# A change to a kernel

A Trainium2 kernel in raw Bass. Each change is traced through the code before it is run; then its result is given, and at the end why.

## The inputs

From the reference program:

~~~python
D_MODEL = 1024
BATCH = 1
SEQ = 256
DEPTH = 1
N_HEADS = 16
N_KV_GROUPS = 4
HEADS_PER_GROUP = N_HEADS // N_KV_GROUPS
D_QK = 96
D_V = 64
CMP_BLOCK = 32
CMP_STRIDE = 16
CMP_HIDDEN = 256
SLC_BLOCK = 64
SLC_TOPN = 16
SLC_QUERY_BLOCK = 64
WINDOW = 512
WIN_QUERY_BLOCK = 128
ATTN_SCALE = D_QK ** -0.5
FORCE_BONUS = 1e6
N_BUCKETS = 32
MAX_DISTANCE = 128
CONV_CHANNELS = D_MODEL
CONV_WIDTH = 31
PEER_HEADS = 8
PEER_NKEYS = 128
PEER_EXPERTS = PEER_NKEYS * PEER_NKEYS
PEER_DQ = 256
PEER_TOPK = 16
PEER_TOKEN_BLOCK = 128
Q_COLS = N_HEADS * D_QK
K_COLS = N_KV_GROUPS * D_QK
V_COLS = N_KV_GROUPS * D_V
NSA_GATE_COLS = 3 * N_HEADS
GLU_COLS = 2 * CONV_CHANNELS
MERGE_COLS = 2 * D_MODEL
IN_SPLITS = (Q_COLS, K_COLS, K_COLS, K_COLS, V_COLS, V_COLS, V_COLS, NSA_GATE_COLS, GLU_COLS, MERGE_COLS)
IN_COLS = sum(IN_SPLITS)
NORM_EPS = 1e-6
NEG_INF = -1e30
kernel_name = 'hybrid_nsa_conformer_peer_block'
~~~

The reference program's inputs, by name, type and shape:

~~~text
x: float32 [1, 256, 1024]
c: float32 [1, 1024]
w_ada: float32 [1, 1024, 6144]
b_ada: float32 [1, 6144]
g_pre_mix: float32 [1, 1024]
g_post_mix: float32 [1, 1024]
g_pre_ffn: float32 [1, 1024]
g_post_ffn: float32 [1, 1024]
rel_table: float32 [32, 16]
w_in: float32 [1, 1024, 7600]
cmp_w1k: float32 [1, 3072, 256]
cmp_w2k: float32 [1, 256, 96]
cmp_pos_k: float32 [1, 32, 96]
cmp_w1v: float32 [1, 2048, 256]
cmp_w2v: float32 [1, 256, 64]
cmp_pos_v: float32 [1, 32, 64]
w_attn_out: float32 [1, 1024, 1024]
conv_w: float32 [1, 31, 1, 1024]
conv_b: float32 [1, 1024]
conv_ln_g: float32 [1, 1024]
conv_ln_b: float32 [1, 1024]
w_conv_out: float32 [1, 1024, 1024]
w_out: float32 [1, 1024, 1024]
peer_wq: float32 [1, 1024, 2048]
peer_subkeys: float32 [1, 8, 2, 128, 128]
peer_u: float32 [1, 16384, 1024]
peer_v: float32 [1, 16384, 1024]
~~~

## The kernel

This version passes the check below. Parts that the changes do not touch are left out, as marked.

~~~python
from contextlib import ExitStack
import numpy as np
import concourse.bass as bass
from concourse import mybir
F32 = mybir.dt.float32
I32 = mybir.dt.int32
U32 = mybir.dt.uint32
ALU = mybir.AluOpType
ACT = mybir.ActivationFunctionType
AX = mybir.AxisListType.X
P = 128
D = 1024
DT = D // P
SEQ = 256
TT = SEQ // P
# ... lines 16 to 28 left out
BUCKETS = 32
MAXDIST = 128
TAPS = 31
PADT = TAPS - 1
PH = 8
NK = 128
TOPK = 16
NE = PH * TOPK
REV = 2 * SEQ - 1
COPIES = 16
EPS = 1e-6
NEG = -1e30
RING = 8
ROUND = 8
CH = 4
CPT = NE // CH
HU = 1
SEG = HU * TOPK // CH
UNITS = TT * CPT // SEG
CO_FIRST = 2
CO_UNITS = [(j, ks) for j in range(CO_FIRST, DT)
            for ks in ((range(0, 4), range(4, 8)) if j % 3 == 1 else (range(0, 3), range(3, 6), range(6, 8)))]
CO_END = {n: j for n, (j, ks) in enumerate(CO_UNITS) if DT - 1 in ks}
T_GLU, T_MERGE, T_QUAD, T_VC, T_V, T_CO, T_AO, T_OUT, T_WQ, TILES = 0, 16, 32, 53, 55, 63, 71, 79, 87, 103
BLK = P - DQK
EVACS = [1] * T_QUAD + [2] * (T_VC - T_QUAD) + [4] * (T_V - T_VC)
T_REV, T_W1 = 28, T_V
SOON, SLOTS, LATE = 12, 16, 84
ATTN_FREE, MERGED_FREE, OUT_FREE = 2, 6, 8
STEPS = [(m, (0,)) for m in range(6)]
for _m in (0, 2, 4):
    STEPS += [(_m, (1,)), (_m + 1, (1,)), (_m + 6, (0, 1)), (_m + 7, (0, 1))]
STEPS += [(m, (0, 1)) for m in range(12, 2 * PH)]
# ... lines 62 to 68 stand in the diff
NCOLS = C_CW + TAPS * DT
VHALF = (2 * GROUPS * DV + 3 * HEADS) // 2
def row_places():
    order, place, before, seen = list(range(SOON)), [], [], {}
    for n in range(TT * NE):
        if n == LATE:
            order = list(range(SOON, SLOTS)) + order
        s = order.pop(0)
        order.append(s)
        place.append(s)
        before.append(seen.get(s, (0, -1)))
        seen[s] = (before[n][0] + 1, n)
    return place, before
PLACE, BEFORE = row_places()
WQ_PLACES = (RING + DT, RING + DT + 1, 6, 7, RING + DT + 2, RING + DT + 3)
def tile_places():
    place, turn, prior, last = [], [], [], {}
    for n in range(TILES):
        m = n - T_WQ
        s = n % RING if n < T_OUT else RING + n - T_OUT if m < 0 else WQ_PLACES[m % 6]
        place.append(s)
        prior.append(last.get(s, -1))
        turn.append(turn[prior[n]] + 1 if s in last else 1)
        last[s] = n
    return place, turn, prior
SLOT, TURN, PRIOR = tile_places()
def used(n):
    return n + 1 if n < T_WQ else T_WQ + 1 + WQ_ORDER.index(n - T_WQ)
OUT_BANK = (2, 6)
MERGE_BANK = [4, 0, 1, 5] + [4, 5] * 2
MERGE_BANK_BEFORE = [max((q for q in range(n) if MERGE_BANK[q] == MERGE_BANK[n]), default=-1)
                     for n in range(TT * DT // 2)]
def landed(n):
    return 16 * (BEFORE[n][0] + 1)
def shares_of(c):
    return [(s, s + 1) for s in range(CH)] if c >= TT * CPT - LAST else [(0, CH)]
def shares_done(c):
    return c + (CH - 1) * max(0, c - (TT * CPT - LAST))
# ... lines 107 to 113 left out
    def link(self, ins):
        self.eng.wait_ge(self.sem, self.add(ins))
    def enter(self, i, per):
        self.base, self.per = self.n + self.k, per
        self.n, self.k = self.base + i * per, 0
    def leave(self, times):
        assert self.k == self.per, self.k
        self.n, self.k = self.base + self.per * times, 0
def build(nc, a, out):
    ctx = ExitStack()
    with ctx:
        def sb(name, shape, dt=F32):
            return ctx.enter_context(nc.sbuf_tensor(name, shape, dt))
        def sem(name):
            return ctx.enter_context(nc.semaphore(name))
        ring = sb("ring", [P, RING, D])
        arena = sb("arena", [P, 12, D])
        front = arena[:, 0:4, :].rearrange("p a b -> p (a b)")
        upad_ = front[:, 0:DT * (PADT + SEQ)]
        vcf = front[:, DT * (PADT + SEQ):DT * (PADT + SEQ) + GROUPS * SEQ]
        vcT = vcf.rearrange("p (g t) -> p g t", g=GROUPS)
        adaw = arena[:, 4:12, :]
        w1 = arena[:, 4:12, :].rearrange("p a b -> p (a b)").rearrange("p (l n) -> p l n", n=HID)
        x = sb("x", [P, TT, D])
        hT = sb("hT", [P, DT, SEQ])
        qk = sb("qk", [P, HEADS * SEQ + GROUPS * 3 * SEQ])
        qf = qk[:, 0:HEADS * SEQ]
        qT = qf.rearrange("p (h t) -> p h t", t=SEQ)
        kT_ = qk[:, HEADS * SEQ:]
        kT = kT_.rearrange("p (g b t) -> p g b t", g=GROUPS, b=3)
        subk = kT_[:, D:D + 2 * PH * NK].rearrange("p (m k) -> p m k", k=NK)
        V = sb("V", [P, TT, 2 * GROUPS * DV])
        gates = sb("gates", [P, TT, 3, HEADS])
        upad = upad_.rearrange("p (j t) -> p j t", j=DT)
        y = sb("y", [P, DT, SEQ])
        yf = y[:, :, :].rearrange("p a b -> p (a b)")
        scratch = [front[:, 2304:2304 + D], yf[:, 0:D]]
        sworks = [v[:, 0:256].rearrange("p (m k) -> p m k", k=NK) for v in scratch]
        cands = [v[:, 256:512].rearrange("p (h c) -> p h c", h=HU) for v in scratch]
        cworks = [v[:, 0:256].rearrange("p (h c) -> p h c", h=HU) for v in scratch]
        onehs = [v[:, 512:512 + 2 * TOPK * TOPK].rearrange("p (u e c) -> p u e c", u=2, c=TOPK) for v in scratch]
        sig = sb("sig", [P, 2 * DT, SEQ])
        first_ada = [adaw[:, s, :] for s in range(8)] + [sig[:, 4 * s:4 * s + 4, :].rearrange("p a b -> p (a b)") for s in range(4)]
        first_ada += [arena[:, s, :] for s in range(4)]
        h2 = sig[:, 8:16, :].rearrange("p a b -> p (a b)").rearrange("p (t d) -> p t d", t=TT)
        tb = arena[:, 8:12, :].rearrange("p a b -> p (a b)").rearrange("p (h t) -> p h t", h=HEADS)
        sc = sb("sc", [P, 4096])
        rows = [sc[:, 2 * D:3 * D], sc[:, 3 * D:4 * D], sig[:, 12:16, :].rearrange("p a b -> p (a b)"),
                V[:, :, :].rearrange("p a b -> p (a b)")]
        query = qT[:, 0:4, :]
        h2T = qT[:, 4:12, :]
        xs = sc[:, 0:2048].rearrange("p (t d) -> p t d", t=TT)
        ohr = sc[0:BUCKETS + 1, 2048:2560]
        cact = sc[:, 3072:4096]
        kcA, kcB, vcAB = (sc[:, 1024 * i:1024 * i + 1024] for i in range(3))
        ssb = sc[:, :].rearrange("p (t m k) -> p t m k", t=TT, k=NK)
        pair = sb("pair", [P, 2 * D])
        S = pair[:, :].rearrange("p (u b t) -> p u b t", u=4, b=2)
        revsb = pair[0:HEADS, 0:512]
        junk = sc[:, 0:1024]
        tmp = pair[:, D:2 * D]
        squares = [junk, yf[:, 0:D]]
        PT = arena[:, 4:8, :].rearrange("p a b -> p (a b)").rearrange("p (u k t) -> p u k t", u=2, t=512)
        scaled = [sc[:, 1024:2048], sc[:, 1024:2048]]
        spare = sb("spare", [P, 2 * D])
        PcT = spare[:, 1024:2048].rearrange("p (u t) -> p u t", u=2)
        htok = spare[0:NCG, 0:512].rearrange("p (u n) -> p u n", u=2)
        tbc = spare[:, 512:512 + TT * HEADS * NCMP].rearrange("p (t h n) -> p t h n", t=TT, h=HEADS)
        rowat = [qk[:, 3 * D:5 * D], pair[:, :]]
        rowat += [ring[:, 2 * i:2 * i + 2, :].rearrange("p a b -> p (a b)") for i in range(3)]
        rowat += [hT[:, :, :].rearrange("p a b -> p (a b)")]
        rowat += [arena[:, 2 * i:2 * i + 2, :].rearrange("p a b -> p (a b)") for i in range(6)]
        rowat += [ring[:, 6:8, :].rearrange("p a b -> p (a b)"), spare[:, :], qk[:, 5 * D:7 * D], qk[:, 0:2 * D]]
        tile_at = [ring[:, i, :] for i in range(RING)]
        tile_at += [arena[:, i, :] for i in (8, 9, 10, 11, 4, 5, 6, 7)]
        tile_at += [spare[:, 0:D], spare[:, D:2 * D],
                    V[:, :, :].rearrange("p a b -> p (a b)"), yf[:, D:2 * D]]
        cols = sb("cols", [P, NCOLS])
        mod = sb("mod", [P, 48])
        modst = sb("modst", [P, 8])
        pre = sb("pre", [P, 2 * DT])
        scale1 = sb("scale1", [P, DT])
# ... lines 196 to 218 left out
        iota16 = sb("iota16", [P, TOPK])
# ... lines 220 to 226 left out
        EU = SEG * CH
        v16 = sb("v16", [P, 2 * HU, TOPK])
        i16 = sb("i16", [P, 2 * HU, TOPK], U32)
        i16f = sb("i16f", [P, 2 * HU, TOPK])
        t16 = sb("t16", [P, HU, TOPK])
        p16 = sb("p16", [P, EU], U32)
        block8 = sb("block8", [P, 64])
        pa = sb("pa", [P, 2, TOPK], U32)
        paf = sb("paf", [P, 2, TOPK])
        e12 = sb("e12", [P, 2, TOPK])
        idx = sb("idx", [P, TT * CPT, CH], I32)
        wgt = sb("wgt", [P, TT * CPT, CH])
        wsum = sb("wsum", [P, HU])
        dot = sb("dot", [P, DEEP, CH])
        gl = sb("gl", [P, DEEP, CH])
        cf = sb("cf", [P, DEEP, CH])
        diag = sig[:, 0:8, :].rearrange("p a b -> p (a b)").rearrange("p (u s c) -> p u s c", u=DEEP, s=CH)
# ... lines 244 to 253 left out
        ring_used, ada_used = sem("ring_used"), sem("ada_used")
# ... lines 255 to 270 left out
        v_chain, v_xs, v_hT, v_y, v_pos, v_sq, v_yn, v_zb = (
            sem(n) for n in ("v_chain", "v_xs", "v_hT", "v_y", "v_pos", "v_sq", "v_yn", "v_zb"))
# ... lines 273 to 293 left out
        def _(sp):
# ... lines 295 to 307 left out
            def load(n):
                if PRIOR[n] >= 0:
                    sp.wait_ge(ring_used, used(PRIOR[n]))
# ... lines 311 to 314 left out
                if n == T_WQ + 5:
                    sp.wait_ge(ring_used, T_WQ)
# ... lines 317 to 337 left out
        def _(g):
# ... lines 339 to 341 left out
            nc.gpsimd.memset(ones[:, :], 1.0 / D).then_inc(g_const, 1)
# ... lines 343 to 345 left out
            nc.gpsimd.iota(iota16[:, :], pattern=[[1, TOPK]], base=0, channel_multiplier=0,
# ... lines 347 to 379 left out
            for n in range(TT * NE):
                c, e = divmod(n, CH)
                if n == 0:
                    g.wait_ge(v_first, 1)
                elif n == 8:
                    g.wait_ge(v_idx, 1)
                elif n % (SEG * CH) == 0:
                    g.wait_ge(v_idx, n // (SEG * CH) + 1)
                if n == ATTN_FREE:
                    g.wait_ge(ring_used, T_OUT)
                if n == MERGED_FREE:
                    g.wait_ge(v_m, TT * DT // 2)
                if n == OUT_FREE:
                    g.wait_ge(ring_used, T_WQ)
                if n == LATE:
                    g.wait_ge(ring_used, TILES)
                    g.wait_ge(p_sc, len(STEPS))
# ... lines 397 to 404 left out
        def _(pe):
# ... lines 406 to 414 left out
            def column_tile(bank, tile, src, ready=None, count=lambda k: k + 1):
# ... lines 416 to 422 left out
                last.then_inc(ring_used, 1)
# ... lines 424 to 428 left out
            for k in range(DT):
# ... lines 430 to 434 left out
                last.then_inc(ring_used, 1)
# ... lines 436 to 440 left out
            def token_tile(k, tile, src, banks, width):
# ... lines 442 to 447 left out
                last.then_inc(ring_used, 1)
# ... lines 449 to 552 left out
            def attention_out_half(t, j):
# ... lines 554 to 562 left out
                last.then_inc(ring_used if t else p_ao, 1)
            def conv_pieces(n):
                j, ks = CO_UNITS[n] if n < len(CO_UNITS) else (DT, ())
                for k in ks:
# ... lines 567 to 571 left out
                    if k == DT - 1:
                        last.then_inc(ring_used, 1)
# ... lines 574 to 599 left out
            def out_part(t, k):
                tile = T_OUT + k
                pe.wait_ge(v_m, (t * DT + k) // 2 + 1)
                if t == 0:
                    pe.wait_ge(ring_in[SLOT[tile]], 16 * TURN[tile])
                for hf in range(2):
                    last = mm(pb[:, OUT_BANK[t] + hf, :], y[:, k, t * P:(t + 1) * P],
                              tile_at[SLOT[tile]][:, hf * 512:(hf + 1) * 512], start=(k == 0), stop=(k == DT - 1))
                return last
# ... lines 609 to 615 left out
            def expert_chunk(c):
                t, i = divmod(c, CPT)
                for e in range(CH):
                    n = c * CH + e
                    pe.wait_ge(row_in[PLACE[n]], landed(n))
                    pe.wait_ge(a_dg, n + 1)
                    for hf in range(2):
                        last = mm(pb[:, 4 + 2 * t + hf, :], diag[:, c % DEEP, e, :],
                                  rowat[PLACE[n]][:, D + hf * 512:D + (hf + 1) * 512],
                                  start=(i == 0 and e == 0), stop=False, skip_group_check=True)
                    last.then_inc(p_row_used, 1)
            def subkey_scores(i):
                m, ts = STEPS[i]
                pe.wait_ge(a_q, i + 1)
                if i >= 2:
                    pe.wait_ge(a_s, i - 1)
                for t in ts:
                    last = mm(pb[:, 2 + i % 2, t * NK:(t + 1) * NK], query[:, i % 4, t * P:(t + 1) * P],
                              subk[:, m, :], start=True, stop=True)
                last.then_inc(p_sc, 1)
            def query_columns(i):
                m, ts = STEPS[i]
                if i >= 2:
                    pe.wait_ge(a_q, i - 1)
                if len(ts) == TT:
                    column_tile(i % 2, T_WQ + m, h2T)
                    return
                pe.wait_ge(ring_in[SLOT[T_WQ + m]], 16 * TURN[T_WQ + m])
                for k in range(DT):
                    if k % 4 == 0:
                        pe.wait_ge(a_h2T, 2 * ts[0] + k // 4 + 1)
                    last = mm(pb[:, i % 2, 0:P], tile_at[SLOT[T_WQ + m]][:, k * P:(k + 1) * P],
                              h2T[:, k, ts[0] * P:(ts[0] + 1) * P], start=(k == 0), stop=(k == DT - 1))
                last.then_inc(ring_used if ts[0] else p_q, 1)
            pe.wait_ge(a_pt, NU)
            for k in range(DT):
                last = out_part(0, k)
            last.then_inc(p_out, 1)
            pe.wait_ge(a_o, 2 * GROUPS * TT)
            for j in range(4):
                attention_out_half(1, j)
            h2_transposes(0)
            pe.wait_ge(sub_in, 16)
            query_columns(0)
            query_columns(1)
            subkey_scores(0)
# ... lines 662 to 689 stand in the diff
            act.wait_ge(s_c, 16)
            fn(cact, cact, ACT.Silu).then_inc(a_c, 1)
            act.wait_ge(g_const, 4)
            fn(turned[:, :], eps[:, :], ACT.Sqrt).then_inc(a_turn, 1)
            act.wait_ge(s_x, 16)
            fn(xs[:, 0, :], x[:, 0, :], ACT.Square, accum_out=ss[:, 0:1]).then_inc(a_ss, 1)
            act.wait_ge(a_ss, TT)
            fn(std[:, 0:TT], ss[:, 0:TT], ACT.Sqrt, scale=1.0 / D, bias=eps[:, :]).then_inc(a_std, 1)
            for b in range(4):
                act.wait_ge(p_xT, b + 1)
                fn(y[:, 2 * b:2 * b + 2, :], pb[:, 4 + b, :].rearrange("p (a t) -> p a t", a=2),
                   ACT.Copy).then_inc(a_xh, 1)
            def evac(n, dst, func):
                act.wait_ge(ring_used, max(n + 1, ROUND))
                fn(dst, pb[:, n if n < ROUND else n % 4, 0:SEQ], func).then_inc(a_evac, 1)
            for n in range(T_MERGE):
                j = n // 2
                if n % 2 == 0:
                    evac(n, upad[:, j, PADT:PADT + SEQ], ACT.Copy)
                else:
                    evac(n, y[:, j, :], ACT.Sigmoid)
                if n == 13:
                    act.wait_ge(p_rev, 1)
                    fn(revsb, pb[0:HEADS, 4, :], ACT.Copy, scale=1.0 / SCALE).then_inc(a_rev, 1)
            for n in range(T_MERGE, T_QUAD):
                evac(n, sig[:, n - T_MERGE, :], ACT.Sigmoid)
            def head_columns(quad, i):
                if quad < GROUPS:
                    return qT[:, quad * REP + i, :]
                return kT[:, i, quad - GROUPS, :]
            for n in range(T_QUAD, T_VC):
                quad, i = divmod(n - T_QUAD, 3)
                act.wait_ge(ring_used, n + 1)
                fn(head_columns(quad, i)[0:DQK, :], pb[0:DQK, n % 4, 0:SEQ], ACT.Copy).then_inc(a_evac, 1)
                fn(head_columns(quad, 3)[i * BLK:(i + 1) * BLK, :], pb[DQK:P, n % 4, 0:SEQ], ACT.Copy).then_inc(a_evac, 1)
            for n in range(T_VC, T_V):
                act.wait_ge(ring_used, n + 1)
# ... lines 727 to 732 left out
            act.wait_ge(ring_used, T_CO)
# ... lines 734 to 798 left out
            def out_norm(t):
                if t:
                    act.wait_ge(ring_used, T_WQ)
# ... lines 802 to 806 left out
                fn(std[:, 2 + t:3 + t], ss[:, 2 + t:3 + t], ACT.Sqrt, scale=1.0 / D, bias=eps[:, :]).then_inc(a_std, 1)
            def ffn_norm(t):
# ... lines 809 to 811 left out
                fn(std[:, 4 + t:5 + t], ss[:, 4 + t:5 + t], ACT.Sqrt, scale=1.0 / D, bias=eps[:, :]).then_inc(a_std, 1)
# ... lines 813 to 819 left out
                fn(wgt[:, SEG * k:SEG * (k + 1), :], wgt[:, SEG * k:SEG * (k + 1), :], ACT.Exp).then_inc(a_wexp, 1)
            def gelu_next():
                fn(turned[:, :], eps[:, :], ACT.Gelu_apprx_tanh).then_inc(a_turn, 1)
            def coefficients(c):
                b = c % DEEP
                if c >= DEEP:
                    act.wait_ge(p_row_used, (c - DEEP + 1) * CH)
                for f, (lo, hi) in enumerate(shares_of(c)):
                    act.wait_ge(v_dot, c * CH + hi)
                    fn(gl[:, b, lo:hi], dot[:, b, lo:hi], ACT.Gelu_apprx_tanh).then_inc(a_gl, 1)
                    act.wait_ge(v_cf, shares_done(c) + f + 1)
                    for s in range(lo, hi):
                        fn(diag[:, b, s, :], ident[:, :], ACT.Copy, scale=cf[:, b, s:s + 1]).then_inc(a_dg, 1)
            def score_out(i):
                m, ts = STEPS[i]
                act.wait_ge(p_sc, i + 1)
                fn(ssb[:, ts[0]:ts[-1] + 1, m, :],
                   pb[:, 2 + i % 2, ts[0] * NK:(ts[-1] + 1) * NK].rearrange("p (t k) -> p t k", k=NK),
                   ACT.Copy).then_inc(a_s, 1)
            def query_out(i):
                m, ts = STEPS[i]
                if ts == (0,):
                    act.wait_ge(p_q, i + 1)
                else:
                    act.wait_ge(ring_used, used(T_WQ + m))
                fn(query[:, i % 4, ts[0] * P:(ts[-1] + 1) * P], pb[:, i % 2, 0:len(ts) * P], ACT.Copy).then_inc(a_q, 1)
            out_norm(0)
            ffn_norm(0)
            h2_out(0)
            query_out(0)
            query_out(1)
            score_out(0)
# ... lines 852 to 874 stand in the diff
                   accum_out=ss[:, 6 + t:7 + t]).then_inc(a_ss, 1)
                act.wait_ge(a_ss, 3 * TT + t + 1)
                fn(std[:, 6 + t:7 + t], ss[:, 6 + t:7 + t], ACT.Sqrt, scale=1.0 / D, bias=eps[:, :]).then_inc(a_std, 1)
            for c in range(1, TT * CPT):
                coefficients(c)
# ... lines 880 to 889 stand in the diff
            fn(turned[:, :], eps[:, :], ACT.Sqrt).then_inc(a_turn, 1)
            finish_tile(1)
        @block.vector
        def _(dve):
            V_ = nc.vector
            ch = Chain(dve, v_chain)
            def ada_part(i, landed, n, w=adaw):
                for s in range(8):
                    dve.wait_ge(landed[s], n * 16 + 16)
                    V_.tensor_tensor_reduce(out=w[:, s, :], in0=w[:, s, :], in1=cact, scale=1.0, scalar=0.0,
                                            op0=ALU.mult, op1=ALU.add, accum_out=modst[:, s:s + 1]
                                            ).then_inc(ada_used, 1)
                dve.wait_ge(ada_used, i * 8 + 8)
                ch.link(V_.tensor_tensor(mod[:, bass.ds(i * 8, 8)], modst[:, :], cols[:, bass.ds(i * 8 + C_BADA, 8)], ALU.add))
            dve.wait_ge(s_x, 16)
            V_.tensor_tensor_reduce(out=xs[:, 1, :], in0=x[:, 1, :], in1=x[:, 1, :], scale=1.0, scalar=0.0,
                                    op0=ALU.mult, op1=ALU.add, accum_out=ss[:, 1:2]).then_inc(a_ss, 1)
            dve.wait_ge(a_std, 1)
            ch.link(V_.reciprocal(rstd[:, 0:TT], std[:, 0:TT]))
            for t in range(TT):
                V_.tensor_scalar(xs[:, t, :], x[:, t, :], rstd[:, t:t + 1], None, ALU.mult).then_inc(v_xs, 1)
            dve.wait_ge(s_cols, 16)
            ch.link(V_.tensor_scalar(scale1[:, :], cols[:, C_BADA + DT:C_BADA + 2 * DT], 1.0, None, ALU.add))
            dve.wait_ge(a_c, 1)
            for k in range(DT):
                for half in range(2):
                    w = first_ada[2 * k + half]
                    dve.wait_ge(ada_in[half * DT + k], 16)
                    V_.tensor_tensor_reduce(out=w, in0=w, in1=cact, scale=1.0, scalar=0.0,
                                            op0=ALU.mult, op1=ALU.add, accum_out=pre[:, half * DT + k:half * DT + k + 1]
                                            ).then_inc(ada_used, 1)
                dve.wait_ge(ada_used, 2 * k + 2)
# ... lines 922 to 929 left out
            with dve.Fori(0, 2) as r:
# ... lines 931 to 937 left out
                for k in range(TAPS):
                    for jj in range(4):
# ... lines 940 to 950 left out
                        elif jj == 3:
# ... lines 952 to 991 left out
            def conv_merged(j):
                dve.wait_ge(ring_used, T_CO + j + 1)
# ... lines 994 to 1058 left out
            def merged(q):
                t, js = q // (DT // 2), slice(2 * (q % (DT // 2)), 2 * (q % (DT // 2)) + 2)
                if t:
                    dve.wait_ge(ring_used, T_AO + js.stop)
# ... lines 1063 to 1073 left out
                dve.wait_ge(a_ss, TT + 2 * t + 1)
                V_.tensor_tensor(scaled[t], pb[:, OUT_BANK[t]:OUT_BANK[t] + 2, :].rearrange("p a b -> p (a b)"), rows[0],
                                 ALU.mult).then_inc(v_sc, 1)
                dve.wait_ge(v_sc, 2 * t + 1)
                dve.wait_ge(a_std, 2 * t + 2)
                ch.link(V_.reciprocal(rstd[:, 2 + t:3 + t], std[:, 2 + t:3 + t]))
                V_.scalar_tensor_tensor(out=x[:, t, :], in0=scaled[t], scalar=rstd[:, 2 + t:3 + t], in1=x[:, t, :],
                                        op0=ALU.mult, op1=ALU.add).then_inc(v_x2, 1)
                dve.wait_ge(v_x2, t + 1)
                V_.tensor_tensor(scaled[t], x[:, t, :], rows[1], ALU.mult).then_inc(v_sc, 1)
                dve.wait_ge(v_sc, 2 * t + 2)
                dve.wait_ge(a_std, 2 * t + 3)
                ch.link(V_.reciprocal(rstd[:, 4 + t:5 + t], std[:, 4 + t:5 + t]))
                V_.scalar_tensor_tensor(out=h2[:, t, :], in0=scaled[t], scalar=rstd[:, 4 + t:5 + t], in1=rows[2],
                                        op0=ALU.mult, op1=ALU.add).then_inc(v_h2, 1)
                dve.wait_ge(v_h2, t + 1)
            dve.wait_ge(rows_in, 48)
            token_norms(0)
            merged(DT // 2)
            merged(DT // 2 + 1)
            def top16(n_rows, src, work, vals, idxs):
                for m in range(n_rows):
                    n = ch.add(V_.max(vals(m)[:, 0:8], src(m)))
                dve.wait_ge(v_chain, n)
                for m in range(n_rows):
                    ch.add(V_.max_index(idxs(m)[:, 0:8], vals(m)[:, 0:8], src(m)))
                    n = ch.add(V_.match_replace(work(m), vals(m)[:, 0:8], src(m), -3.0e38))
                dve.wait_ge(v_chain, n)
                for m in range(n_rows):
                    n = ch.add(V_.max(vals(m)[:, 8:16], work(m)))
                dve.wait_ge(v_chain, n)
                for m in range(n_rows):
                    n = ch.add(V_.max_index(idxs(m)[:, 8:16], vals(m)[:, 8:16], work(m)))
# ... lines 1107 to 1113 stand in the diff
                    top16(2 * HU, lambda m: ssb[:, t, 2 * HU * q + m, :], lambda m: swork[:, m, :],
                          lambda m: v16[:, m, :], lambda m: i16[:, m, :])
                if part == 1:
                    ch.add(V_.tensor_copy(i16f[:, :, :], i16[:, :, :]))
                    for h in range(HU):
                        n = ch.add(V_.tensor_tensor(cand[:, h, :].rearrange("p (a b) -> p a b", a=TOPK),
                                                    pair[:, h, 0, :].unsqueeze(2).broadcast_to((P, TOPK, TOPK)),
                                                    pair[:, h, 1, :].unsqueeze(1).broadcast_to((P, TOPK, TOPK)), ALU.add))
                    dve.wait_ge(v_chain, n)
                    top16(HU, lambda h: cand[:, h, :], lambda h: cwork[:, h, :], lambda h: t16[:, h, :],
                          lambda h: p16[:, h * TOPK:(h + 1) * TOPK])
                if part == 2:
                    ch.add(V_.tensor_single_scalar(pa[:, 0, :], p16[:, :], 4, ALU.logical_shift_right))
                    ch.link(V_.tensor_single_scalar(pa[:, 1, :], p16[:, :], TOPK - 1, ALU.bitwise_and))
                    ch.link(V_.tensor_copy(paf[:, :, :], pa[:, :, :]))
                    ch.link(V_.tensor_tensor(oneh, iota16[:, :].unsqueeze(1).unsqueeze(1).broadcast_to((P, 2, TOPK, TOPK)),
                                             paf[:, :, :].unsqueeze(3).broadcast_to((P, 2, TOPK, TOPK)), ALU.is_equal))
                    ch.link(V_.tensor_tensor(oneh, oneh, i16f[:, :, :].unsqueeze(2).broadcast_to((P, 2, TOPK, TOPK)),
                                             ALU.mult))
                    ch.link(V_.tensor_reduce(e12[:, :, :], oneh, AX, ALU.add))
                    V_.scalar_tensor_tensor(out=idx[:, SEG * k:SEG * (k + 1), :].rearrange("p a b -> p (a b)"),
                                            in0=e12[:, 0, :], scalar=float(NK), in1=e12[:, 1, :],
                                            op0=ALU.mult, op1=ALU.add).then_inc(v_idx, 1)
                    V_.tensor_tensor(weights(k), t16[:, :, :], t16[:, :, 0:1].broadcast_to((P, HU, TOPK)),
                                     ALU.subtract).then_inc(v_wsub, 1)
                    dve.wait_ge(v_wsub, k + 1)
            def weights(k):
                return wgt[:, SEG * k:SEG * (k + 1), :].rearrange("p a b -> p (a b)").rearrange(
                    "p (h k) -> p h k", h=HU)
            def softmax_sum(k):
                w = weights(k)
                dve.wait_ge(a_wexp, k + 1)
# ... lines 1146 to 1158 stand in the diff
                                                scalar=0.0, op0=ALU.mult, op1=ALU.add,
                                                accum_out=dot[:, c % DEEP, s:s + 1]).then_inc(v_dot, 1)
                    dve.wait_ge(a_gl, shares_done(c) + f + 1)
                    V_.tensor_tensor(cf[:, c % DEEP, lo:hi], gl[:, c % DEEP, lo:hi], wgt[:, c, lo:hi],
                                     ALU.mult).then_inc(v_cf, 1)
            sub = cands[0][:, 0, :].rearrange("p (a b) -> p a b", a=TOPK)[:, 0:8, 0:8]
            eights = onehs[0][:, :, 0:8, 0:8]
            def decode(lo, shift, mask, one, n, width):
                ps = slice(lo, lo + n)
                ch.add(V_.tensor_single_scalar(pa[:, 0, ps], p16[:, ps], shift, ALU.logical_shift_right))
                ch.link(V_.tensor_single_scalar(pa[:, 1, ps], p16[:, ps], mask, ALU.bitwise_and))
                ch.link(V_.tensor_copy(paf[:, :, ps], pa[:, :, ps]))
                ch.link(V_.tensor_tensor(one, iota16[:, 0:width].unsqueeze(1).unsqueeze(1).broadcast_to((P, 2, n, width)),
                                         paf[:, :, ps].unsqueeze(3).broadcast_to((P, 2, n, width)), ALU.is_equal))
                ch.link(V_.tensor_tensor(one, one, i16f[:, :, 0:width].unsqueeze(2).broadcast_to((P, 2, n, width)),
                                         ALU.mult))
                ch.link(V_.tensor_reduce(e12[:, :, ps], one, AX, ALU.add))
                V_.scalar_tensor_tensor(out=idx[:, 0:SEG, :].rearrange("p a b -> p (a b)")[:, ps],
                                        in0=e12[:, 0, ps], scalar=float(NK), in1=e12[:, 1, ps],
                                        op0=ALU.mult, op1=ALU.add).then_inc(v_idx if lo else v_first, 1)
            def first_unit():
                dve.wait_ge(a_s, max(SCORED[0][0:2 * HU]))
                for m in range(2):
                    n = ch.add(V_.max(v16[:, m, 0:8], ssb[:, 0, m, :]))
                dve.wait_ge(v_chain, n)
                n = ch.add(V_.tensor_tensor(sub, v16[:, 0, 0:8].unsqueeze(2).broadcast_to((P, 8, 8)),
                                            v16[:, 1, 0:8].unsqueeze(1).broadcast_to((P, 8, 8)), ALU.add))
                for m in range(2):
                    k = ch.add(V_.max_index(i16[:, m, 0:8], v16[:, m, 0:8], ssb[:, 0, m, :]))
                dve.wait_ge(v_chain, n)
                ch.link(V_.tensor_copy(block8[:, :].rearrange("p (a b) -> p a b", a=8), sub))
                ch.link(V_.max(t16[:, 0, 0:8], block8[:, :]))
                ch.add(V_.max_index(p16[:, 0:8], t16[:, 0, 0:8], block8[:, :]))
# ... lines 1192 to 1195 left out
                for m in range(2):
                    k = ch.add(V_.match_replace(sworks[0][:, m, :], v16[:, m, 0:8], ssb[:, 0, m, :], -3.0e38))
                dve.wait_ge(v_chain, k)
                for m in range(2):
                    k = ch.add(V_.max(v16[:, m, 8:16], sworks[0][:, m, :]))
                dve.wait_ge(v_chain, k)
                for m in range(2):
                    k = ch.add(V_.max_index(i16[:, m, 8:16], v16[:, m, 8:16], sworks[0][:, m, :]))
                whole = cands[0][:, 0, :].rearrange("p (a b) -> p a b", a=TOPK)
                ch.link(V_.tensor_tensor(whole, v16[:, 0, :].unsqueeze(2).broadcast_to((P, TOPK, TOPK)),
                                        v16[:, 1, :].unsqueeze(1).broadcast_to((P, TOPK, TOPK)), ALU.add))
                ch.link(V_.tensor_copy(i16f[:, :, 8:16], i16[:, :, 8:16]))
                ch.link(V_.tensor_copy(sub, block8[:, :].rearrange("p (a b) -> p a b", a=8)))
                ch.link(V_.max(t16[:, 0, 8:16], cands[0][:, 0, :]))
                ch.link(V_.max_index(p16[:, 8:16], t16[:, 0, 8:16], cands[0][:, 0, :]))
                decode(8, 4, TOPK - 1, onehs[0][:, :, 0:8, :], 8, TOPK)
                V_.tensor_tensor(weights(0), t16[:, :, :], t16[:, :, 0:1].broadcast_to((P, HU, TOPK)),
                                 ALU.subtract).then_inc(v_wsub, 1)
                dve.wait_ge(v_wsub, 1)
                dve.wait_ge(v_idx, 1)
            dve.wait_ge(g_const, 4)
            def finish_tile(t):
                dve.wait_ge(rows_in, 64)
                dve.wait_ge(a_ss, 3 * TT + t + 1)
                ch.link(V_.tensor_tensor(scaled[1], pb[:, 4 + 2 * t:6 + 2 * t, :].rearrange("p a b -> p (a b)"),
                                         rows[3], ALU.mult))
                dve.wait_ge(a_std, 6 + t)
                ch.link(V_.reciprocal(rstd[:, 6 + t:7 + t], std[:, 6 + t:7 + t]))
                for hf in range(2):
                    cs = slice(hf * 512, (hf + 1) * 512)
                    V_.scalar_tensor_tensor(out=x[:, t, cs], in0=scaled[1][:, cs], scalar=rstd[:, 6 + t:7 + t],
                                            in1=x[:, t, cs], op0=ALU.mult, op1=ALU.add).then_inc(v_out, 1)
                dve.wait_ge(v_out, 2 * (t + 1))
# ... lines 1229 to 1249 stand in the diff
            finish_tile(1)
def bucket(dist):
    exact = BUCKETS // 2
    nf = np.maximum(dist, 1).astype(np.float32)
    big = exact + (np.log(nf / np.float32(exact)) / np.float32(np.log(MAXDIST / exact)) * np.float32(BUCKETS - exact)).astype(np.int32)
    b = np.where(dist < exact, dist, np.minimum(big, BUCKETS - 1))
    return np.where(dist < 0, BUCKETS, b)
def onehot(dist):
    return (bucket(dist)[None] == np.arange(BUCKETS + 1).reshape((-1,) + (1,) * dist.ndim)).astype(np.float32)
def column_tiles(w, width):
    n = w.shape[1] // width
    t = np.zeros((n, P, DT, P), w.dtype)
    t[:, :, :, 0:width] = w.reshape(DT, P, n, width).transpose(2, 1, 0, 3)
    return t.reshape(n, P, D)
def rows128(v):
    return np.concatenate([v, np.zeros((P - v.shape[0],) + v.shape[1:], v.dtype)], axis=0)
def kernel(**inputs):
    import concourse.bacc as _bacc
    from concourse.bass_utils import run_bass_kernel_spmd as _run
    f = {n: np.ascontiguousarray(v) for n, v in inputs.items()}
    w_in = f["w_in"][0]
    sizes = [HEADS * DQK] + [GROUPS * DQK] * 3 + [GROUPS * DV] * 3 + [3 * HEADS, 2 * D, 2 * D]
    at = np.cumsum([0] + sizes)
    q, kc, ks, kw, vc, vs, vw, gn, glu, gm = (w_in[:, at[i]:at[i + 1]] for i in range(10))
    glu_t = column_tiles(glu, P)
    heads = [v[:, i * DQK:(i + 1) * DQK] for v, n in ((q, HEADS), (kc, GROUPS), (ks, GROUPS), (kw, GROUPS)) for i in range(n)]
    quads = [c for o in range(0, len(heads), 4) for i in range(3)
             for c in (heads[o + i], heads[o + 3][:, i * BLK:(i + 1) * BLK])]
    vtile = np.zeros((DT, P, D), w_in.dtype)
    vtile[:, :, 0:256] = vs.reshape(DT, P, 256)
    vtile[:, :, 256:512] = vw.reshape(DT, P, 256)
    vtile[:, :, 512:560] = gn.reshape(DT, P, 48)
    glu_t = glu_t.reshape(2, DT, P, D).transpose(1, 0, 2, 3).reshape(2 * DT, P, D)
    slabs = glu_t[0:8].reshape(8, P, DT, P).transpose(2, 1, 0, 3).reshape(DT, P, D)
    stream = [slabs, glu_t[8:], column_tiles(gm, P)]
    stream += [column_tiles(np.concatenate(quads, axis=1), P), column_tiles(vc, P)]
    stream += [vtile, column_tiles(f["w_conv_out"][0], P), column_tiles(f["w_attn_out"][0], P),
               f["w_out"][0].reshape(DT, P, D), column_tiles(f["peer_wq"][0], P)]
# ... lines 1288 to 1293 left out
    arrays = {
        "x": f["x"][0], "c": f["c"][0],
        "w_ada": f["w_ada"][0].T.reshape(48, P, D),
# ... lines 1297 to 1306 left out
        "subkeys": f["peer_subkeys"][0].reshape(2 * PH, NK, P).transpose(2, 0, 1),
# ... lines 1308 to 1315 left out
    o = nc.dram_tensor("out_y", (SEQ, D), F32, kind="ExternalOutput").ap()
    build(nc, aps, o)
    r = _run(nc, [feed], core_ids=[0])
    return r.results[0]["out_y"].reshape(1, SEQ, D)
~~~

## The check

Each version is built for the chip and then run in the instruction-level simulator with its race detector on. The run must end, and the outputs must be finite and agree with the reference within bounds. A version can fail by a data race, a semaphore race, a deadlock, NaN or inf, wrong values, a read of memory that it has not written, or a refusal by the build. The simulator fills memory that was never written with NaN and refuses most reads of bytes that still belong to an earlier tile.

## Change 1, to the kernel above

~~~diff
--- before.py
+++ after.py
@@ -62,7 +62,6 @@
 SCORED = [[1 + min(i for i, (mm, ts) in enumerate(STEPS) if mm == m and t in ts) for m in range(2 * PH)]
           for t in range(TT)]
 WQ_ORDER = [m for m, ts in STEPS if TT - 1 in ts]
-EARLY = 7
 DEEP = 4
 LAST = 3
 C_BADA, C_GPM, C_GOM, C_GPF, C_GOF, C_CB, C_LG, C_LB, C_CW = 0, 48, 56, 64, 72, 80, 88, 96, 104
@@ -662,28 +661,28 @@
             subkey_scores(1)
             for j in range(4, DT):
                 attention_out_half(1, j)
-            for k in range(DT):
+            for k in range(4):
                 out_part(1, k).then_inc(ring_used, 1)
             query_columns(2)
             query_columns(3)
             subkey_scores(2)
             subkey_scores(3)
+            for k in range(4, DT):
+                out_part(1, k).then_inc(ring_used, 1)
+            query_columns(4)
             expert_chunk(0)
-            query_columns(4)
             query_columns(5)
             subkey_scores(4)
             subkey_scores(5)
             h2_transposes(1)
             pe.wait_ge(a_h2T, 4)
-            for i in range(6, EARLY):
-                query_columns(i)
-                subkey_scores(i)
+            query_columns(6)
             for c in range(1, TT * CPT):
                 expert_chunk(c)
-                if 1 < c and EARLY + c - 2 < len(STEPS):
-                    subkey_scores(EARLY + c - 2)
-                if EARLY + c - 1 < len(STEPS):
-                    query_columns(EARLY + c - 1)
+                if c + 5 < len(STEPS):
+                    subkey_scores(c + 5)
+                if c + 6 < len(STEPS):
+                    query_columns(c + 6)
         @block.scalar
         def _(act):
             fn = nc.scalar.activation
@@ -852,23 +851,20 @@
             score_out(1)
             unit_exp(0)
             gelu_next()
+            query_out(2)
+            query_out(3)
+            score_out(2)
+            score_out(3)
             coefficients(0)
             fn(turned[:, :], eps[:, :], ACT.Sqrt).then_inc(a_turn, 1)
             out_norm(1)
-            query_out(2)
-            query_out(3)
+            query_out(4)
             ffn_norm(1)
             gelu_next()
-            score_out(2)
-            score_out(3)
-            query_out(4)
             query_out(5)
             score_out(4)
             score_out(5)
             h2_out(1)
-            for i in range(6, EARLY):
-                query_out(i)
-                score_out(i)
             def finish_tile(t):
                 act.wait_ge(p_row_used, NE * (t + 1))
                 fn(junk, pb[:, 4 + 2 * t:6 + 2 * t, :].rearrange("p a b -> p (a b)"), ACT.Square,
@@ -880,10 +876,10 @@
                 if c % SEG == 2 and c // SEG + 1 < UNITS:
                     unit_exp(c // SEG + 1)
                     gelu_next()
-                if 2 < c and EARLY + c - 3 < len(STEPS):
-                    score_out(EARLY + c - 3)
-                if 1 < c and EARLY + c - 2 < len(STEPS):
-                    query_out(EARLY + c - 2)
+                if 1 < c and c + 4 < len(STEPS):
+                    score_out(c + 4)
+                if c + 5 < len(STEPS):
+                    query_out(c + 5)
                 if c == CPT + 2:
                     finish_tile(0)
                     gelu_next()
@@ -1107,7 +1103,7 @@
                 dve.wait_ge(v_chain, n)
             def retrieve(k, part):
                 t, q = divmod(k, CPT // SEG)
-                swork, cand, cwork, oneh = (v[min(k, 1)] for v in (sworks, cands, cworks, onehs))
+                swork, cand, cwork, oneh = (v[min(k // 2, 1)] for v in (sworks, cands, cworks, onehs))
                 pair = v16[:, :, :].rearrange("p (h c) k -> p h c k", c=2)
                 if part == 0:
                     dve.wait_ge(a_s, max(SCORED[t][2 * HU * q:2 * HU * (q + 1)]))
@@ -1146,13 +1142,15 @@
                 ch.link(V_.tensor_reduce(wsum[:, :], w, AX, ALU.add))
                 ch.link(V_.reciprocal(wsum[:, :], wsum[:, :]))
                 ch.link(V_.tensor_tensor(w, w, wsum[:, :].unsqueeze(2).broadcast_to((P, HU, TOPK)), ALU.mult))
-            def expert_dots(c):
+            def expert_dots(c, between=lambda s: None):
                 k, b = divmod(c, SEG)
                 if b == 0:
                     softmax_sum(k)
                 for f, (lo, hi) in enumerate(shares_of(c)):
                     for s in range(lo, hi):
                         n = c * CH + s
+                        if 0 < s < CH - 1:
+                            between(s)
                         u = rowat[PLACE[n]][:, 0:D]
                         dve.wait_ge(row_in[PLACE[n]], landed(n))
                         V_.tensor_tensor_reduce(out=u, in0=u, in1=h2[:, c // CPT, :], scale=1.0,
@@ -1229,21 +1227,13 @@
             first_unit()
             merged(DT - 2)
             merged(DT - 1)
-            expert_dots(0)
+            expert_dots(0, lambda s: retrieve(1, s - 1) if s else None)
+            retrieve(1, 2)
             token_norms(1)
-            retrieve(1, 0)
             for c in range(1, TT * CPT):
                 k, b = divmod(c, SEG)
                 expert_dots(c)
-                if c == 1:
-                    retrieve(1, 1)
-                    retrieve(1, 2)
-                elif c == 2:
-                    retrieve(2, 0)
-                    retrieve(2, 1)
-                elif c == 3:
-                    retrieve(2, 2)
-                elif b and k + 2 < UNITS:
+                if b and k + 2 < UNITS:
                     retrieve(k + 2, b - 1)
                 if c == CPT + 3:
                     finish_tile(0)
~~~

### Trace

1. Hunks in order.
 - `EARLY = 7` removed.
 - PE: `out_part(1, k)` split 4+4 around query_columns(2), (3) and subkey_scores(2), (3); `query_columns(4)` now precedes `expert_chunk(0)`. The early loop becomes `query_columns(6)`, and the main loop runs scores c+5 and columns c+6.
 - ACT: query_out(2), (3) and score_out(2), (3) move before `coefficients(0)`, and query_out(4) before `ffn_norm(1)`. score_out(6) leaves the prologue with query_out(6). The loop runs score_out(c+4) from c=2 and query_out(c+5) from c=1.
 - DVE: scratch choice `min(k // 2, 1)`; `expert_dots` gains `between`; retrieve(1, *) moves into chunk 0; the c=1..3 special cases are dropped.

2. Constants. HU=1, TOPK=16, CH=4 give SEG=4, CPT=32, UNITS=16. STEPS has 6 + 3·4 + 4 = 22 entries: 0..5 are (m,(0,)); 6 (0,(1,)), 7 (1,(1,)), 8 (6), 9 (7), 10 (2,(1,)), 11 (3,(1,)), 12 (8), 13 (9), 14 (4,(1,)), 15 (5,(1,)), 16 (10), 17 (11), 18..21 (12..15).

3. Does the removed EARLY survive in a printed use? The old uses lie in the PE prologue, the PE loop, the ACT prologue and the ACT loop, and all are replaced. Lines 62 to 68 are printed in the diff. No printed use remains.

4. PE loop indices. Prologue columns are 0..6 and scores 0..5. The loop gives c=1: score 6, column 7; c=2: score 7, column 8; c=15: score 20, column 21; c=16: score 21. All 22 are issued once and in order.

5. ACT loop indices. The prologue has query_out 0..5 and score_out 0..5. At c=1 `c + 5` gives query_out(6); score_out starts at c=2 with 6. At c=16 query_out(21); at c=17 score_out(21). query_out(6) is not in the prologue, which fits the loop. Every step appears once, in order, so the counters `a_q` and `a_s` match the step number.

6. PE prologue against ACT, for deadlock. query_columns(2) waits `a_q >= 1`, subkey_scores(2) waits `a_q >= 3` and `a_s >= 1`, and subkey_scores(3) waits `a_q >= 4`, `a_s >= 2`. ACT runs query_out(2), (3) right after `unit_exp(0)` and `gelu_next()`. unit_exp(0) needs DVE's `v_wsub` from first_unit, which precedes chunk 0 on DVE and needs only `a_s` at SCORED[0][0:2], that is 2: score_out(1), before it. No cycle.

7. The second half of `out_part(1, k)` comes after subkey_scores(3), which needs ACT's query_out(3), reached after unit_exp(0). `out_part(1, k)` waits `v_m >= (8+k)//2+1`: k=0 gives 5, k=4 gives 7, k=7 gives 8. DVE issues merged(4), merged(5), then first_unit, then merged(6), merged(7). k=0..3 need v_m 5, 6, issued before first_unit. first_unit needs a_s 2, from subkey_scores(0), (1), earlier on PE. So DVE passes, and v_m 7, 8 follow. Could merged(6) depend on PE work beyond? It waits `ring_used >= T_AO + js.stop` = 71+6 = 77, and merged(7) 79; these come from attention_out_half(1, j), before out_part(1, ·). Closed.

8. `ring_used` order. used() for tiles below T_WQ is n+1; out_part(1,k) gives 80..87. query_columns(2), (3) are (0,) steps with `ts[0]` 0, so they increment `p_q`, not ring_used; query_columns(4) likewise. Thus the split does not disturb ring counts: the first ring_used after 87 is still step 6. WQ_ORDER follows STEPS containing 1: m=0, 1, 6, 7, 2, 3, 8, ...; issue order equals step order. Counts hold.

9. WQ tile arrival. WQ_PLACES are 16, 17, 6, 7, 18, 19 for m=0..5. m=2, 3 take ring slots 6 and 7, whose PRIOR tiles are T_CO+7=70 and earlier or AO tiles (78, 77), all below T_OUT; their used counts are at most 79. m=4, 5 go to V and yf[:, D:2D].
 `if n == T_WQ + 5: sp.wait_ge(ring_used, T_WQ)` holds tile 5 until 87. yf[:, D:2D] is y for k=4..7, read by out_part(·, k>=4): protected. Tile m=4 (place 18, V) has no printed wait; lines 311 to 314 are left out. Does PE need tile 5 before 87? query_columns(4) comes after all out_parts, (5) later still. No cycle.

10. `a_q` reuse of `query[:, i % 4]`. query_out(4) writes slot 0, last read by subkey_scores(0). query_out waits p_q >= 5, incremented by query_columns(4), after subkey_scores(3) on PE. MATMULs complete in program order per the Trainium skill's TensorE page, so p_q 5 implies scores 0..3 are done. For query_out(6) (slot 2, t=1 half) ring_used 88 follows scores 2..5. In the loop query_out(c+5) waits for column c+5, issued after score c+4 of the prior trip; slot reuse needs score c+1. Closed.

11. PSUM banks 0..3. Columns use bank i%2, scores 2+i%2; OUT_BANK = (2, 6), so out_part(0) uses 2, 3 and out_part(1) uses 6, 7. Does anything between the two halves of out_part(1) touch banks 6, 7? query_columns uses 0/1, subkey_scores 2/3. expert_chunk(0) is t=0: banks 4, 5. The accumulation in 6, 7 is uninterrupted. h2_transposes' banks are left out; h2_transposes(1) keeps its place after scores 5.

12. ACT deadlock for the remainder. coefficients(0) waits v_dot hi=4, so DVE must finish chunk 0 dots, now with retrieve(1, 0) and (1, 1) between. `0 < s < CH - 1` means s=1, 2, calling retrieve(1,0) and retrieve(1,1). retrieve(1, 0) waits `a_s >= max(SCORED[0][2:4])`= 4. score_out(2), (3) now precede coefficients(0) on ACT, and subkey_scores(3) on PE comes before the second out_parts. Met.ACT reaches them without DVE beyond first_unit. No deadlock here.

13. Scratch for unit 1. `min(k // 2, 1)` gives k=1 → 0, where the old form gave 1. So retrieve(1, ·) now uses `scratch[0] = front[:, 2304:2304 + D]`, not `yf[:, 0:D]`. Who else holds front columns 2304..3327? `front = arena[:, 0:4, :]`, so these are arena rows 2 and 3 (flat 2048..4095).

14. rowat places: 0 is qk, 1 pair, 2..4 ring, 5 hT, 6..11 `arena[:, 2 * i:2 * i + 2, :]` for i=0..5. Place 7 is arena rows 2:4, flat 2048..4095, and covers all of scratch[0]. `row_places` starts with `list(range(SOON))` and pops from the front, so PLACE[7] = 7 with BEFORE (0, -1). The gather of row n=7 writes it.

15. When may gather n=7 be issued? GpSimd waits at n=0 for `v_first >= 1`; at n=2 for `ring_used >= 79`; at n=6, `MERGED_FREE`, for `v_m >= 8`. The n=8 waits (`v_idx`, `OUT_FREE`) come after n=7. Hence n=7 may go once merged(7) is done. Lines 397 to 404 are left out; BEFORE[7] gives no earlier user to wait for, and the printed waits carry nothing from retrieve(1).

16. DVE order: `first_unit()` (scratch[0] at k=0), `merged(DT - 2)`, `merged(DT - 1)` giving v_m 8, then `expert_dots(0, ...)` with retrieve(1, 0), (1, 1) and retrieve(1, 2). So the v_m gate covered first_unit's scratch, and unit 1's use follows the gate. Is there some reverse order, where retrieve(1) waits on row 7? Chunk 0 waits `row_in` only for n=0..3 (places 0..3); row 7 is waited for in chunk 1. Neither direction is ordered: `match_replace` into swork (2304..2559), the cand add (2560..2815) and oneh (2816..3327) run against the DMA into the same bytes. If the row lands first, its values are destroyed and chunk 1 reads wrong weights; if later, the scratch is overwritten.

17. Remaining places. k=2, 3 → index 1, yf[:, 0:D]: retrieve(2, 0) at c=1, b=1, after token_norms(1), which waits `a_ss >= 5` for the out_norm(1) square; that follows `ring_used >= 87`. Reads of y are done. retrieve(2, 0) waits for SCORED[0][4:6] = 6, supplied by the ACT prologue. Those hold.

18. Forecast: the index tables and counters fit, and no cycle appears. The fault is the unit-1 scratch in arena rows 2:4, written by DVE after v_m 8 while the gather of row 7, released by that same v_m 8, writes those bytes with no semaphore between. A race report is expected before any value comparison.

Verdict before the run: it fails with a data race (chance of passing: 4 in 100).

### Result

The version failed with a data race.

~~~text
RaceCondition: Single-core race (core 0)
WRITE(arena) without proper synchronization with prior op WRITE(arena) that updates row_in7 to 16, but this WRITE only waited on row_in7 >= 0. The prior op is SDMA packets on SWDGE queue 0 (qPoolDynamic) engines 0,1,2,3,4,5,6,7,8,9,10,11,12,13,14,15 (#61 on engine 0).
Prior Instruction I-423 :  PL DMACopy out=[dt.float32@arena_set+2048:[[12288, 128], [1, 2048]]] in=[dt.float32@in_peer_uv_set:[[2048, 16384], [1, 2048]], dt.int32@idx_set+7:[[256, 128], [1, 1]], R[Pool_last_index_421]] queue=qPoolDynamic mode=Copy oob_is_err=True cce_op=AluOpType.bypass single_packet=False ant_dge_precooked=False  update:S[row_in7]+=16
Current Instruction I-8145 : DVE MatchReplace out=[dt.float32@arena_set+2304:[[12288, 128], [1, 128]]] in=[dt.float32@v16_set:[[32, 128], [1, 8]], dt.float32@sc_set+256:[[4096, 128], [1, 128]]] imm_value=-3e+38  update:S[v_chain]++1
~~~

## Trying a fix

Step 16 found it: MatchReplace at arena+2304 is retrieve(1, 0) after `min(k // 2, 1)`; the prior DMA at +2048 is row 7, row_in7 to 16, unawaited. Unit 1 needs `yf[:, 0:D]`, finished before `out_norm(1)`, likely its user through `squares[1]`, so part 2 must precede dot 3.

~~~diff
--- before.py
+++ after.py
@@ -1104,5 +1104,5 @@
             def retrieve(k, part):
                 t, q = divmod(k, CPT // SEG)
-                swork, cand, cwork, oneh = (v[min(k // 2, 1)] for v in (sworks, cands, cworks, onehs))
+                swork, cand, cwork, oneh = (v[min(k, 1)] for v in (sworks, cands, cworks, onehs))
                 pair = v16[:, :, :].rearrange("p (h c) k -> p h c k", c=2)
                 if part == 0:
@@ -1150,5 +1150,5 @@
                     for s in range(lo, hi):
                         n = c * CH + s
-                        if 0 < s < CH - 1:
+                        if 0 < s:
                             between(s)
                         u = rowat[PLACE[n]][:, 0:D]
@@ -1229,5 +1229,4 @@
             merged(DT - 1)
             expert_dots(0, lambda s: retrieve(1, s - 1) if s else None)
-            retrieve(1, 2)
             token_norms(1)
             for c in range(1, TT * CPT):
~~~

Unit 1 leaves row 7's bytes. Its `a_s >= 4` follows `subkey_scores(3)` and thus the first four `out_part(1, k)`, the last readers of `y` tiles 0 to 3. All three parts precede the fourth `v_dot`, which `coefficients(0)` awaits before `out_norm(1)`. Counts stay the same. The risk is an unprinted user of `yf[:, 0:D]`, or a hidden fault in the moved `query_columns(4)`; the printed order makes passing likely. Chance of passing: 84 in 100.

The patched version passed the check.

The patched version passed, which confirms the order in the simulator; it was not run on a chip. Unit 1 is off the row's bytes, so the fault is cured. The scratch line is taken back, and the fourth dot of chunk 0 now stands behind `retrieve(1, 2)`. By the printed order, placing that part after `token_norms(1)` would also serve, so "must precede dot 3" was too strict; that placement was not run. That `out_norm(1)` uses `squares[1]` was a guess, marked likely, and it stays one, as lines 802 to 806 are left out. No hunk was tested alone.

## Why change 1 failed

The count that releases row 7, `v_m` 8, is raised by `merged(DT - 1)`, before `expert_dots(0, ...)`, so it covers `first_unit` but not unit 1. Before the change, `min(k, 1)` put unit 1 in `yf[:, 0:D]`, used only after `token_norms(1)`.

A chip could give wrong values (not run): the Trainium skill's page "DMA: Bandwidth & Descriptors" says a DMA's data has landed only at the full completion count.

The trace in hindsight. The forecast was right. Steps 13 to 16 decided it.

Step 9 is false in "PRIOR tiles are T_CO+7=70 and earlier or AO tiles (78, 77)": place 6 last held tile 78 and place 7 tile 71, with used counts 79 and 72. Its bound of 79 still holds. Step 1 is inexact in "retrieve(1, *) moves into chunk 0": in the changed version only parts 0 and 1 run between the dots of chunk 0, and `retrieve(1, 2)` follows `expert_dots(0, ...)`; the verdict does not depend on it.

Step 15 left lines 397 to 404 open, and the message settles that no wait there helped. Step 9 left lines 311 to 314 open and step 11 the banks of `h2_transposes`; the patched version passed with the changed order of the PE and ACT instructions untouched. No second fault was named.

To carry over. When a change moves a use of shared scratch earlier or to another copy, compare its bytes with every DMA destination and check that the semaphore count which releases that DMA is raised after the last scratch use, or that the scratch use waits until the DMA has reached its full count and its data has been read.
